# A change to a kernel

A Trainium2 kernel in Tile. Each change is traced through the code before it is run; then its result is given, and at the end why.

## The inputs

From the reference program:

~~~python
D_MODEL = 1024
BATCH = 1
SEQ = 128
DEPTH = 1
DEC_BATCH = 1
DEC_SEQ = 2048
PAST_LEN = 128
GRID_W = 64
D_MIX = D_MODEL
D_CONV = D_MIX // 2
D_MLSTM = D_MIX - D_CONV
N_HEADS = 4
HEAD_DIM = D_MLSTM // N_HEADS
N_GATES = 4 * N_HEADS
D_IN = 3 * D_CONV + 4 * D_MLSTM + N_GATES
D_FF = ((8 * D_MODEL // 3 + 127) // 128) * 128
CHUNK = 128
EPS = 1e-6
kernel_name = 'hymba_conv_mlstm_diffusion_step'
_drawn_inputs = setup_inputs
def setup_inputs(seed: int = 0) -> dict:
    key = jax.random.key(seed)
    ks = jax.random.split(key, 24)
    nrm = lambda k, shape, scale: scale * jax.random.normal(k, shape, jnp.float32)
    forget_bias = jnp.linspace(3.0, 6.0, N_HEADS)
    gate_offset = jnp.zeros((4, N_HEADS), jnp.float32).at[1].set(forget_bias).at[3].set(forget_bias)
    return {
        'x_prompt': nrm(ks[0], (BATCH, SEQ, D_MODEL), 1.0),
        'x_sample': nrm(ks[1], (DEC_BATCH, DEC_SEQ, D_MODEL), 1.0),
        'state_C': nrm(ks[2], (DEC_BATCH, DEPTH, 2, N_HEADS, HEAD_DIM, HEAD_DIM), 0.5),
        'state_n': nrm(ks[3], (DEC_BATCH, DEPTH, 2, N_HEADS, HEAD_DIM), 0.5),
        'state_m': nrm(ks[4], (DEC_BATCH, DEPTH, 2, N_HEADS), 1.0),
        'c': nrm(ks[5], (DEC_BATCH, D_MODEL), 1.0),
        'c_ctx': nrm(ks[6], (D_MODEL,), 1.0),
        'w_mod': nrm(ks[7], (DEPTH, D_MODEL, 6 * D_MODEL), D_MODEL ** -0.5),
        'b_mod': nrm(ks[8], (DEPTH, 6 * D_MODEL), 0.02),
        'norm1': 1.0 + nrm(ks[9], (DEPTH, D_MODEL), 0.02),
        'w_in': nrm(ks[10], (DEPTH, D_MODEL, D_IN), D_MODEL ** -0.5),
        'b_gate': gate_offset + nrm(ks[11], (DEPTH, 4, N_HEADS), 0.1),
        'conv_sc_w': nrm(ks[12], (DEPTH, 3, D_CONV), 3 ** -0.5),
        'conv_sc_b': nrm(ks[13], (DEPTH, D_CONV), 0.02),
        'mh_norm': 1.0 + nrm(ks[14], (DEPTH, D_MLSTM), 0.02),
        'w_out': nrm(ks[15], (DEPTH, D_MIX, D_MODEL), D_MIX ** -0.5),
        'norm2': 1.0 + nrm(ks[16], (DEPTH, D_MODEL), 0.02),
        'w_up': nrm(ks[17], (DEPTH, D_MODEL, 2 * D_FF), D_MODEL ** -0.5),
        'conv_ffn_w': nrm(ks[18], (DEPTH, 3, 2 * D_FF), 3 ** -0.5),
        'conv_ffn_b': nrm(ks[19], (DEPTH, 2 * D_FF), 0.02),
        'w_down': nrm(ks[20], (DEPTH, D_FF, D_MODEL), D_FF ** -0.5),
        'final_norm': 1.0 + nrm(ks[21], (D_MODEL,), 0.02),
    }
def setup_inputs(seed=0):
    import zlib
    import numpy as np
    out = dict(_drawn_inputs(seed))
    spreads = {}
    factors = {'state_C': 8.0,
     'state_n': 8.0,
     'state_m': 8.0,
     'conv_sc_b': 6.361,
     'mh_norm': 8.0,
     'norm2': 5.013,
     'conv_ffn_b': 6.142,
     'final_norm': 2.752}
    for name, (base, spread) in spreads.items():
        noise = np.random.default_rng([zlib.crc32(name.encode()), seed]).standard_normal(out[name].shape)
        drawn = base * np.exp(spread * noise) if base else spread * noise
        out[name] = __import__('jax').numpy.asarray(drawn.astype(out[name].dtype))
    for name, factor in factors.items():
        out[name] = (out[name] * factor).astype(out[name].dtype)
    return out
~~~

## The kernel

This version passes the check below. Parts that the changes do not touch are left out, as marked.

~~~python
from contextlib import ExitStack
from itertools import chain, count, islice
import numpy as np
import concourse.bass as bass
import concourse.tile as tile
from concourse import mybir
from concourse._compat import with_exitstack
F32 = mybir.dt.float32
F32R = mybir.dt.float32r
AF = mybir.ActivationFunctionType
ALU = mybir.AluOpType
AX = mybir.AxisListType
PSUM = bass.MemoryType.PSUM
DRAM = bass.MemoryType.DRAM
P = 128
D = 1024
KT = 8
NCH = 17
T = NCH * P
NL = 16
H = 4
# ... lines 22 to 24 left out
NB = 272
EPS = 1e-6
QS = 128 ** -0.5
NEG = -1.0e30
WN = 1056
BL = [(i, min(384, T - i)) for i in range(0, T, 384)]
NU = 1088
HALF = ((0, 288, 2), (1152, 512, 1))
SW = 2304
BA = (0, 1, 2)
BB = (3, 4, 5)
def bc(ap, shape):
    return ap.to_broadcast(shape)
def chunks(b):
    t0, n = BL[b]
    return range(t0 // P, (t0 + n) // P)
def spans(t0, t1):
    return [(a, b, v) for a, b, v in ((t0, min(t1, P), 0), (max(t0, P), t1, 1)) if a < b]
@with_exitstack
def hymba_kernel(ctx: ExitStack, tc: tile.TileContext, I, O):
    nc = tc.nc
    V, S, G, PE, Q = nc.vector, nc.scalar, nc.gpsimd, nc.tensor, nc.sync
    dr = ctx.enter_context(tc.tile_pool(name="dr", bufs=1, space=DRAM))
    cst = ctx.enter_context(tc.tile_pool(name="cst", bufs=1))
    pst = ctx.enter_context(tc.tile_pool(name="pst", bufs=1, space=PSUM))
    kD = dr.tile([H, P, T], F32, name="kD")
    qD = dr.tile([H, P, T], F32, name="qD")
    oD = dr.tile([H, P, T], F32, name="oD")
# ... lines 53 to 73 left out
    modT = cst.tile([P, 48, 2], F32, name="modT")
    ab = cst.tile([P, 2, KT, 2], F32, name="ab")
# ... lines 76 to 80 left out
    def run(g, side=None, every=1):
        for i, _ in enumerate(g):
            if side and i % every == 0:
                next(side, None)
    pin = tc.keep_in_program_order
    def in_order(first):
        behind = {}
        for i in nc.cur_bb.bb.instructions[first:]:
            if i.engine in behind:
                tc.add_manual_dep(i, behind[i.engine].name, mybir.DependencyInfo(
# ... lines 91 to 96 left out
    def load_w(src, n=1024):
        return split_w(get_w(src, n), n)
    def split_w(st, n=1024):
        wh = wp.tile([P, WN], F32R, name="wh")
        S.activation(wh[:, :n], st[:, :n], AF.Copy)
# ... lines 102 to 105 left out
    def affine(n, k0, k1):
        s0 = 8 if n == 0 else 32
        V.scalar_tensor_tensor(ab[:, n, k0:k1], modT[:, s0 + k0:s0 + k1, :], 1.0,
                               bc(nrm[:, n, k0:k1, None], [P, k1 - k0, 2]), op0=ALU.add, op1=ALU.mult)
    def inv_rms(ss, n, r):
# ... lines 111 to 115 left out
        for i0, i1, w in ((0, n // P, P), (n // P, nch, n % P)):
            if i0 < i1 and w:
                V.tensor_scalar(r[:w, i0:i1], ps[:w, i0:i1], 1.0 / D, EPS, op0=ALU.mult, op1=ALU.add)
                G.tensor_tensor(r[:w, i0:i1], r[:w, i0:i1], mhalf[:w, i0:i1], op=ALU.pow)
    def spread(r, n):
        ps = pst.tile([P, 512], F32, name="st")
        for i in range((n + P - 1) // P):
            w = min(P, n - i * P)
            PE.matmul(ps[:, i * P:i * P + w], bc(r[:w, i:i + 1], [w, P]), ident[:w, :w], start=True, stop=True)
        return ps
    def load_x(b, src, pool, name, bufs):
        t0, n = BL[b]
        xt = []
        for kh in range(2):
            x = pool.tile([P, 4, 384], F32, name=name, bufs=bufs)
            Q.dma_start(x[:, :, :n], src[4 * kh:4 * kh + 4, :, t0:t0 + n].rearrange("k p t -> p k t"))
            xt.append(x)
        return xt
    def rcol(b):
        t0, n = BL[b]
        return rc[:, t0 // P:(t0 + n) // P]
    def squares(b, xt):
        n = BL[b][1]
        ss = ssp.tile([P, 384], F32, name="ss")
        for k in range(KT):
            x = xt[k // 4][:, k % 4, :n]
# ... lines 142 to 148 left out
    def apply(b, xt, norm):
        t0, n = BL[b]
        rb = spread(rcol(b), n)
        hH, hL = h_pair()
        sh = 0 if norm == 0 else 24
        for k in range(KT):
            x = xt[k // 4][:, k % 4]
            for a, e, v in spans(t0, t0 + n):
                a, e = a - t0, e - t0
                V.scalar_tensor_tensor(x[:, a:e], x[:, a:e], ab[:, norm, k, v:v + 1], rb[:, a:e],
                                       op0=ALU.mult, op1=ALU.mult)
                sv = modT[:, sh + k, v:v + 1]
                if k % 2 == 0:
                    S.activation(hH[:, k, a:e], x[:, a:e], AF.Identity, bias=sv)
                    V.scalar_tensor_tensor(hL[:, k, a:e], x[:, a:e], sv, hH[:, k, a:e].bitcast(F32),
                                           op0=ALU.add, op1=ALU.subtract)
                else:
                    S.activation(x[:, a:e], x[:, a:e], AF.Identity, bias=sv)
                    S.activation(hH[:, k, a:e], x[:, a:e], AF.Copy)
                    G.tensor_sub(hL[:, k, a:e], x[:, a:e], hH[:, k, a:e].bitcast(F32))
        return hH, hL
    def h_pair():
        pool = hps[next(turn) % 3]
        return [pool.tile([P, KT, 384], F32R, name=n) for n in ("hH", "hL")]
    def make_h(b, src, norm):
        return apply(b, load_x(b, src, xp, "xt", 2), norm)
    def acc_tile():
        return pas[next(accs) % len(pas)].tile([P, 512], F32, name="acc")
    def gemm(w, h, n):
        (wh, wl), (hH, hL) = w, h
        acc = acc_tile()
        for k in range(KT):
# ... lines 181 to 183 left out
            PE.matmul(acc[:, :n], w_l, hH[:, k, :n], start=False, stop=(k == KT - 1))
        return acc
    ORDER = (6, 0, 1, 5, 2, 4, 3)
    def pieces(hf, q):
        t0, nb, _ = HALF[hf]
        if hf == 0:
            return (t0 + 2 * nb * q, t0 + 2 * nb * q + nb), nb, lambda kk: ((4 * q + kk) * nb, (4 * q + kk + 1) * nb)
        w = nb // 2
        return (t0 + w * q, t0 + w * q + nb), w, lambda kk: (kk * nb + q * w, kk * nb + (q + 1) * w)
    def sums(hf, pool, qs=range(2), direct=()):
        for q in qs:
            ts, w, cols_of = pieces(hf, q)
            nb = HALF[hf][1]
            h0, o = (ts[0], 0) if hf == 0 else (HALF[hf][0], ts[0] - HALF[hf][0])
            rb = pool.tile([P, 576], F32, name="rb", bufs=1)
            for i, s in enumerate(ts):
                ps = pst.tile([P, 512], F32, name="st")
                for c in range(s // P, (s + w - 1) // P + 1):
                    a, e = max(s, c * P), min(s + w, (c + 1) * P)
                    PE.matmul(ps[:, a - s:e - s], bc(rc[:, c:c + 1], [P, P]), ident[:, a - c * P:e - c * P],
                              start=True, stop=True)
                S.activation(rb[:, i * w:(i + 1) * w], ps[:, :w], AF.Copy)
            def load(kk):
                f = pool.tile([P, SW], F32, name="F", bufs=2)
                for i, k in ((4, kk + 4), (6, kk)):
# ... lines 209 to 227 stand in the diff
                G.tensor_sub(f[:, 2], f[:, 5], f[:, 7])
                V.tensor_sub(f[:, 3], f[:, 4], f[:, 1])
                c0, c1 = cols_of(kk)
                for i in direct:
# ... lines 232 to 242 stand in the diff
    def split(hf, i):
        put_f(get_f(hf, i), hf, i)
    def get_f(hf, i, parts=range(2)):
        f = fpool.tile([P, SW], F32, name="F", bufs=2)
        w = 2 * HALF[hf][1] * HALF[hf][2]
        o, n = parts[0] * w, len(parts) * w
        Q.dma_start(f[:, :n], tDs[hf][i, :, o:o + n])
        return f
    def put_f(f, hf, i, parts=range(2)):
        w = 2 * HALF[hf][1] * HALF[hf][2]
        o = parts[0] * w
        th, tl = slots[i]
        for p in parts:
            q = slice(p * w, (p + 1) * w)
            x = f[:, p * w - o:(p + 1) * w - o]
            S.activation(th[:, q], x, AF.Copy)
            V.tensor_sub(tl[:, q], x, th[:, q].bitcast(F32))
    def get_up(j):
        st = fp.tile([P, 2, 1024], F32, name="st", bufs=2)
        for m in range(2):
            Q.dma_start(st[:, m], I["w_up"][m * FT + j])
        return st
    def weights(st):
        a11, a12, a21, a22 = (st[:, m, k:k + 512] for m in range(2) for k in (0, 512))
        s = fp.tile([P, 512], F32, name="s", bufs=1)
        def part(a, on_pool):
            wh = fp.tile([P, 512], F32R, name="wh", bufs=3)
            wl = fp.tile([P, 512], F32R, name="wl", bufs=3)
            S.activation(wh, a, AF.Copy)
# ... lines 272 to 280 left out
    def stages(st):
        for hf in range(2):
            for j in range(FT):
                for i, w in enumerate(weights(st if hf + j == 0 else get_up(j))):
# ... lines 285 to 287 left out
    with ExitStack() as ph1:
        wp = ph1.enter_context(tc.tile_pool(name="wp", bufs=4))
        xp = ph1.enter_context(tc.tile_pool(name="xp", bufs=2))
        pas = [ph1.enter_context(tc.tile_pool(name="pa", bufs=2, space=PSUM))]
        sqp = ph1.enter_context(tc.tile_pool(name="sqp", bufs=2))
        rp = ph1.enter_context(tc.tile_pool(name="rp", bufs=6))
# ... lines 294 to 296 left out
        rq = ph0.enter_context(tc.tile_pool(name="rq", bufs=2))
        phr = ExitStack()
        gp = phr.enter_context(tc.tile_pool(name="gp", bufs=1, side="right"))
        php = ExitStack()
        pas.append(php.enter_context(tc.tile_pool(name="pa1", bufs=2, space=PSUM)))
# ... lines 302 to 307 left out
        def load_vg(j):
            return [load_w(I["w_vg"][j, kk], WN) for kk in range(2)]
        def vg(blocks, hs, ws):
            for b in blocks:
                hH, hL = hs[b]
                for j in range(2):
                    for c in chunks(b):
                        o = c * P - BL[b][0]
                        acc = acc_tile()
                        for k in range(KT):
                            w_h, w_l = (x[:, (k % 4) * 264:(k % 4 + 1) * 264] for x in ws[2 * j + k // 4])
                            a_h, a_l = hH[:, k, o:o + P], hL[:, k, o:o + P]
# ... lines 320 to 326 stand in the diff
                        V.tensor_add(gates[:, c, j * 8:(j + 1) * 8], acc[:, 256:264],
                                     bgate[:, j * 8:(j + 1) * 8])
                        yield
        def head(w, b, h, hs, dst, func, scale):
            t0, n = BL[b]
            acc = gemm(w, hs[b], n)
            r = rp.tile([P, 384], F32, name="row")
            S.activation(r[:, :n], acc[:, :n], func, scale=scale)
            if func == AF.Sigmoid:
                S.activation(r[:, :n], r[:, :n], AF.Copy, scale=mhn[:, h:h + 1])
            Q.dma_start(dst[h][:, t0:t0 + n], r[:, :n])
        def heads(blocks, hs, w0, dst, func, scale, by_block=False):
            if by_block:
                ws = [load_w(I["w_in"][w0 + h]) for h in range(H)]
                for b in blocks:
                    for h in range(H):
                        head(ws[h], b, h, hs, dst, func, scale)
                        yield
                return
            for h in range(H):
                w = load_w(I["w_in"][w0 + h])
# ... lines 348 to 357 stand in the diff
                    Q.dma_start(yD[m][:, t0:t0 + n], yr[:, :n])
                stores.clear()
            def get():
                for src in islice(todo, 1):
                    got.append(get_w(src))
            def split():
                if got:
                    ws.append(split_w(got.pop(0)))
            for m in range(4):
                wc, wx, wb = ws[:3]
# ... lines 368 to 376 stand in the diff
                    if j < 2:
# ... lines 378 to 384 stand in the diff
                    S.activation(yr[:, :n], cr[:, :n], AF.Identity, bias=scw[:, m, 3:4], scale=scw[:, m, 1:2])
                    for s0, s1, v in spans(t0, t0 + n):
                        w = GW if v else P
                        uu = cr[:, s0 - t0:s1 - t0].rearrange("p (r w) -> p r w", w=w)
                        yy = yr[:, s0 - t0:s1 - t0].rearrange("p (r w) -> p r w", w=w)
                        V.scalar_tensor_tensor(yy[:, :, 1:], uu[:, :, :w - 1], scw[:, m, 0:1],
                                               yy[:, :, 1:], op0=ALU.mult, op1=ALU.add)
                        V.scalar_tensor_tensor(yy[:, :, :w - 1], uu[:, :, 1:], scw[:, m, 2:3],
# ... lines 393 to 401 stand in the diff
                    if j == 0:
# ... lines 403 to 410 stand in the diff
            r = rc[:, BL[grp[0]][0] // P:sum(BL[grp[-1]]) // P]
            ps = pst.tile([P, 512], F32, name="st")
            cols = [(ss, o) for b, ss in zip(grp, sss) for o in range(0, BL[b][1], P)]
            for i, (ss, o) in enumerate(cols):
                PE.matmul(ps[:, i:i + 1], ss[:, o:o + P], ones[:, 0:1], start=True, stop=True)
# ... lines 416 to 458 stand in the diff
                    _, m, b = steps[k]
                    t0, n = BL[b]
                    xr = rp.tile([P, 384], F32, name="row")
                    Q.dma_start(xr[:, :n], I["x"][m][:, t0:t0 + n])
                    rows.append(xr)
            def close(b, m, xr):
                t0, n = BL[b]
                Q.dma_start(xD[m][:, t0:t0 + n], xr[:, :n])
                if m == 0:
                    second = b in grps[1]
                    sq = sss[b] = (rq if second else ssp).tile([P, 384], F32, name="cr" if second else "ss")
                else:
                    sq = sqp.tile([P, 384], F32, name="sq")
                S.activation(sq[:, :n], xr[:, :n], AF.Square)
                return b, m, sq
            def add(b, m, sq):
# ... lines 475 to 489 stand in the diff
                if len(behind) > 1:
                    squared.append(close(*behind.pop(0)))
                if k + 4 < len(steps):
                    if k % 4 < 2:
                        got.append(get_w(I["w_out"][steps[k - k % 4 + 4 + k % 4][1]]))
# ... lines 495 to 521 stand in the diff
            def mod_pe(mt):
                st = stp.tile([P, 1024], F32, name="wm", bufs=5)
                Q.dma_start(st, I["w_mod"][mt])
                ps = acc_tile()
                for k in range(KT):
                    PE.matmul(ps[:, :P], st[:, k * P:(k + 1) * P], bc(csil[:, k, None, :], [P, 64, 2]),
                              start=(k == 0), stop=(k == KT - 1))
                V.tensor_scalar(modT[:, mt, :], ps[:, :2], bmod[:, mt:mt + 1], None, op0=ALU.add)
            def mods(k0, k1):
# ... lines 531 to 534 left out
            Q.dma_start(bmod, I["b_mod"])
            mod_pe(8)
            Q.dma_start(nrm, I["norms"])
            mod_pe(0)
            affine(0, 0, 1)
            Q.dma_start(ident, I["ident"])
            mods(1, 2)
            xs = {3: load_x(3, I["x"], xp, "xt", 2)}
            ss = squares(3, xs[3])
            mods(2, 4)
            ws = load_vg(0)
            inv_rms(ss, 384, rcol(3))
            mods(4, 8)
            hs[3] = apply(3, xs[3], 0)
            ws += load_vg(1)
            Q.dma_start(bgate, I["b_gate"].to_broadcast([P, 16]))
            cB = stp.tile([P, 2, 1024], F32, name="cB")
            def late():
                Q.dma_start(scw, I["conv_sc_w"])
                Q.dma_start(mhn, I["mh_norm"])
                Q.dma_start(maskN, I["maskN"])
                Q.dma_start(fw, I["conv_ffn"])
                Q.dma_start(cB.rearrange("p v f -> p (v f)"), I["cr"].to_broadcast([P, 2048]))
                S.activation(cB, cB, AF.Silu)
            def mod_dve():
                for mt in range(16, 48):
                    st = stp.tile([P, 1024], F32, name="wm", bufs=5)
                    Q.dma_start(st, I["w_modr"][mt - 16])
                    t = stp.tile([P, 2], F32, name="mt", bufs=2)
                    for v in range(2):
                        jk = pm.tile([P, 2, 512], F32, name="y")
                        V.scalar_tensor_tensor(jk.rearrange("p a b -> p (a b)"), st, 1.0, cB[:, v], op0=ALU.mult, op1=ALU.mult,
                                               accum_out=t[:, v:v + 1])
                    V.tensor_scalar(modT[:, mt, :], t, bmod[:, mt:mt + 1], None, op0=ALU.add)
                    if mt == 39:
                        affine(1, 0, KT)
                    yield
            def prep(b):
                xs[b] = load_x(b, I["x"], stp, "xs", 4)
                ss = squares(b, xs[b])
                yield
                inv_rms(ss, BL[b][1], rcol(b))
                yield
                hs[b] = apply(b, xs[b], 0)
                yield
            def first_stats(mod):
                for b in BA:
                    ss = squares(b, load_x(b, I["x"], xp, "xt", 2))
                    yield
                    yield from islice(mod, 3)
                    inv_rms(ss, BL[b][1], rcol(b))
                    yield
            def down_sums():
                n = KH * P // 2
                todo = [(m, q) for m in range(4) for q in range(2)]
                def load(m, q):
                    t = []
                    for mm, oo in ((m + 4, (n * 2, 0)), (m, (0, n * 2))):
                        x = stp.tile([P, 4, 384], F32, name="xs", bufs=4).rearrange("p a b -> p (a b)")
                        for i, o in enumerate(oo):
                            y = x[:, i * n:(i + 1) * n]
                            pin(Q.dma_start(y, I["w_down"][mm][:, o + q * n:o + (q + 1) * n]))
                            t.append(y)
                    return t
                t = load(*todo[0])
                yield
                for k, (m, q) in enumerate(todo):
                    nt = load(*todo[k + 1]) if k < 7 else None
# ... lines 603 to 610 left out
                    for i, x in enumerate((a22, a11, a21, a12)):
                        Q.dma_start(wsD[i, m][:, q * n:(q + 1) * n], x)
                    t = nt
            late()
            mod = mod_dve()
            side = chain(first_stats(mod), mod, down_sums())
            run(vg((3,), hs, ws), prep(4))
            run(vg((4,), hs, ws), prep(5))
            run(vg((5,), hs, ws))
            run(heads(BB, hs, 16, kD, AF.Copy, 1.0), side)
            run(heads(BB, hs, 12, qD, AF.Copy, QS), side)
            run(shortconv(BB, hs), side)
            go = heads(BB, hs, 20, oD, AF.Sigmoid, 1.0, by_block=True)
            for b in BA:
                run(islice(go, 4), side)
                hs[b] = make_h(b, I["x"], 0)
            run(side)
        ml = phr.enter_context(tc.tile_pool(name="ml", bufs=1, side="right"))
        WG, EM, AC = range(3)
        def row_scans(ls, ir, groups, m_in, dst):
            b = gt.tile([P, P], F32, name="rb")
# ... lines 632 to 666 left out
        def gate_phase():
# ... lines 668 to 683 left out
                ps = pm.tile([P, 512], F32, name="S")
# ... lines 685 to 690 left out
                ps = pm.tile([P, 512], F32, name="S")
# ... lines 692 to 707 left out
                ps = pm.tile([P, 512], F32, name="S")
# ... lines 709 to 713 left out
            o, dec, _ = yield from row_scans(ls, ir, [(0, 64), (64, 128)], lat_m, nD[H:])
            yield
            cols = ml.tile([P, 3, P], F32, name="cols")
            ps = pm.tile([P, 512], F32, name="S")
# ... lines 718 to 720 left out
            ps = pm.tile([P, 512], F32, name="S")
            PE.matmul(ps[:, :P], bc(dec[:, 0:1], [P, P]), ident, start=True, stop=True)
            decB = ml.tile([P, P], F32, name="decB")
# ... lines 724 to 732 left out
                ps = pm.tile([P, 512], F32, name="S")
# ... lines 734 to 738 left out
            o2, _, nl2 = yield from row_scans(ls2, ir2, [(0, 4), (32, 36)], ctx_m, nD[:H])
# ... lines 740 to 748 left out
            return cols, colc, decB
# ... lines 750 to 752 left out
        def load2(pool, name, src, c, hp, bufs=3):
# ... lines 754 to 760 left out
        class Sums:
            def __init__(self, c, hp):
                self.c, self.hp = c, hp
            def load(self):
                self.k2, self.v2 = load2(ml, "k2", kD, self.c + 1, self.hp), load_v(self.c + 1, self.hp)
            def first(self):
                c, hp = self.c, self.hp
                wg = colsel(colc if c < 0 else cols, WG, max(c, 0), hp)
                ps = pm.tile([P, 512], F32, name="S")
# ... lines 770 to 772 left out
                S.activation(self.kT, ps[:, :256], AF.Copy)
                self.vw = ms.tile([P, 2, 2, 129], F32, name="vw", bufs=3)
                V.tensor_tensor(self.vw, bc(self.v2[:, :, None, :], [P, 2, 2, 129]),
                                bc(wg[:, :, :, None], [P, 2, 2, 129]), op=ALU.mult)
            def second(self):
# ... lines 778 to 782 left out
                if c < 0:
                    so = ml.tile([P, 2, 2, 129], F32, name="sb", bufs=4)
                    S.activation(so.rearrange("p h d n -> p h (d n)"), pk[:, :, :258], AF.Copy)
                    Q.dma_start(O["s"][:, 2 * hp:2 * hp + 2], so)
                    return
                sb = sbs[hp]
                S.activation(sb[:, :, 0, :], pk[:, :, :129], AF.Copy)
                if c:
                    nsb = ml.tile([P, 2, 2, 129], F32, name="sb", bufs=4)
                    for h in range(2):
                        r = 64 + c * 4 + 2 * hp + h
                        V.scalar_tensor_tensor(nsb[:, h, 1, :], sb[:, h, 1, :], decB[:, r:r + 1],
                                               pk[:, h, 129:258], op0=ALU.mult, op1=ALU.add)
                    sbs[hp] = nsb
                Q.dma_start(sD[hp, c], sb)
        class Mix:
            def __init__(self, c, hp):
                self.c, self.hp = c, hp
                self.cols = colc if c < 0 else cols
            def load(self):
                c, hp = self.c, self.hp
                self.k2, self.v2 = load2(ml, "k2", kD, c + 1, hp), load_v(c + 1, hp)
                self.q2 = load2(mb, "q2", qD, c + 1, hp)
                if c >= 0:
                    self.sb = ml.tile([P, 2, 2, 129], F32, name="sb", bufs=4)
                    Q.dma_start(self.sb, sD[hp, c])
            def rows(self):
# ... lines 810 to 814 left out
            def mask(self):
                W = self.R[:, :, 0]
                G.tensor_add(W, W, bc(maskN[:, None], [P, 2, 2, P]))
            def exps(self):
                c, hp, W = self.c, self.hp, self.R[:, :, 0]
                acol = colsel(self.cols, AC, max(c, 0), hp)
                for h in range(2):
                    for d in range(2):
                        S.activation(W[:, h, d], W[:, h, d], AF.Exp, bias=acol[:, h, d:d + 1])
            def scores(self):
                self.psS = pm.tile([P, 512], F32, name="S")
                for h in range(2):
                    PE.matmul(self.psS[:, h * P:(h + 1) * P], self.k2[:, h], self.q2[:, h], start=True, stop=True)
            def queries(self):
                if self.c >= 0:
                    Z = self.R[:, :, 1]
                    V.tensor_tensor(Z, Z, bc(self.q2[:, :, None, :], [P, 2, 2, P]), op=ALU.mult)
            def weigh(self):
                W = self.R[:, :, 0]
                V.tensor_tensor(W, bc(self.psS[:, :256].rearrange("p (h t) -> p h t", h=2)[:, :, None, :],
                                      [P, 2, 2, P]), W, op=ALU.mult)
            def out(self):
                c, sf = self.c, sfs[self.hp]
                self.y = y = pm.tile([P, 2, 512], F32, name="y", bufs=2)
                for h in range(2):
                    for d in range(2):
                        o = y[:, h, d * 129:(d + 1) * 129]
                        if c >= 0:
                            PE.matmul(o, self.R[:, h, 1, d], sf[:, h] if d == 0 else self.sb[:, h, 1],
# ... lines 844 to 855 stand in the diff
                V.scalar_tensor_tensor(den, yv[:, :, :, 128], -1.0, den, op0=ALU.mult, op1=ALU.max)
                V.reciprocal(den, den)
            def heads(self):
                yv, den = self.yv, self.den
                hv = self.hv = mb.tile([P, 2, P], F32, name="hv", bufs=4)
                ss = self.ss = mb.tile([P, 2], F32, name="hss", bufs=2)
                sj = mb.tile([P, P], F32, name="sj", bufs=2)
                for h in range(2):
                    S.activation(hv[:, h], yv[:, h, 0, :P], AF.Copy, scale=den[:, h, 0:1])
                for h in range(2):
                    V.scalar_tensor_tensor(hv[:, h], yv[:, h, 1, :P], den[:, h, 1:2], hv[:, h],
# ... lines 867 to 872 stand in the diff
                G.tensor_tensor(ss, ss, mhalf[:, :2], op=ALU.pow)
            def scale(self):
                for h in range(2):
                    S.activation(self.hv[:, h], self.hv[:, h], AF.Copy, scale=self.ss[:, h:h + 1])
            def gate(self):
                self.o2 = load2(mb, "o2", oD, self.c + 1, self.hp, 5)
            def turn(self):
                self.psT = pst.tile([P, 512], F32, name="st")
                for h in range(2):
                    PE.transpose(self.psT[:, h * P:(h + 1) * P], self.hv[:, h], ident)
            def third(self):
                o2 = self.o2
                V.tensor_tensor(o2, self.psT[:, :256].rearrange("p (h t) -> p h t", h=2), o2, op=ALU.mult)
            def last(self):
                hp, t0 = self.hp, (self.c + 1) * P
                Q.dma_start(yD[4 + 2 * hp:6 + 2 * hp, :, t0:t0 + P].rearrange("h d t -> d h t"), self.o2)
                if hp:
                    done.add(self.c + 1)
        def weave(units, fill, rate, stages):
            n = len(units)
            for i in range(-max(k for k, _ in stages), n + 4):
# ... lines 894 to 896 left out
                if -1 <= i < n + 3:
                    for _ in range(int((i + 2) * rate) - int((i + 1) * rate)):
                        next(fill, None)
        run(vg(BA, hs, load_vg(0) + load_vg(1)))
        with tc.tile_pool(name="gt", bufs=1, side="right") as gt:
            gph = gate_phase()
            kh = heads(BA, hs, 16, kD, AF.Copy, 1.0)
            while True:
                try:
                    next(gph)
                except StopIteration as e:
                    cols, colc, decB = e.value
                    break
                next(kh, None)
                next(kh, None)
            run(kh)
        php.close()
        del pas[1]
        pm = phr.enter_context(tc.tile_pool(name="pm1", bufs=1, space=PSUM))
        sbs, sfs = [], []
        for hp in range(2):
            sb = ml.tile([P, 2, 2, 129], F32, name="sb", bufs=4)
            Q.dma_start(sb[:, :, 1, :], I["state"][:, 1, 2 * hp:2 * hp + 2, :])
            sbs.append(sb)
            sf = ml.tile([P, 2, 129], F32, name=f"sf{hp}")
            Q.dma_start(sf, I["state"][:, 0, 2 * hp:2 * hp + 2, :])
# ... lines 923 to 960 stand in the diff
    cur = {}
    def load_u(x, g, p, c, j, half):
        a, e = CK[c]
        t0 = (2 * g + p) * PN + half * NB
        x = x[:, :(e - a) * NB]
        Q.dma_start(x.rearrange("p (j t) -> p j t", t=NB),
                    uD[j * KH + a:j * KH + e, :, t0:t0 + NB].rearrange("j p t -> p j t"))
        return x
    def first_forms():
        for cs_ in (((0, 0), (0, 1)), ((0, 2), (1, 0))):
            f, o = fpool.tile([P, SW], F32, name="F", bufs=2), 0
# ... lines 972 to 975 left out
    with ph2:
# ... lines 977 to 979 left out
        slots.update({i: slot(i, "left") for i in ORDER[2:]})
        def conv(hf, j, ra, rg):
            n, r0 = NU, hf * GW
            t2 = up.tile([P, 2, NU], F32, name="tt", bufs=1)
            def tap(o, i, w):
                V.scalar_tensor_tensor(o, i, w, o, op0=ALU.mult, op1=ALU.add)
            for h, raw in ((0, ra), (1, rg)):
# ... lines 987 to 989 left out
                S.activation(t[:, :n], raw[:, r0:r0 + n], AF.Identity, bias=bb, scale=w1)
# ... lines 991 to 1007 left out
        side = sums(1, fpool)
        cv = iter(())
        while ahead:
            nxt = next(prods, None)
            if nxt:
                ahead.append(nxt)
            hf, j, i, (wh, wl) = ahead.pop(0)
            if i == 0:
                bank = {}
                raw = [up.tile([P, NU + GW], F32, name=f"raw{m}") for m in range(2)]
                _, nb, npair = HALF[hf]
# ... lines 1019 to 1024 left out
            if late and i == 4:
                late.pop()()
# ... lines 1027 to 1031 left out
            for p in range(npair):
# ... lines 1033 to 1035 left out
                for kk in range(4):
                    c0 = (4 * p + kk) * nb
                    rh, rl = (t[:, c0:c0 + nb] for t in slots[ORDER[i]])
                    w = slice(kk * P, (kk + 1) * P)
                    PE.matmul(acc, wh[:, w], rh, start=(kk == 0 and i in (0, 1, 5)), stop=False, skip_group_check=True)
                    PE.matmul(acc, wh[:, w], rl, start=False, stop=False, skip_group_check=True)
                    PE.matmul(acc, wl[:, w], rh, start=False, stop=(kk == 3), skip_group_check=True)
                if i < 3:
# ... lines 1044 to 1046 left out
                    S.activation(cp[i, p], acc, AF.Copy)
# ... lines 1048 to 1050 left out
                if other is None:
                    S.activation(dst, acc, AF.Copy)
# ... lines 1053 to 1056 left out
            next(cv, None)
            if i == 6:
                for _ in cv:
                    pass
                cv = conv(hf, j, *raw)
                if not hf:
                    next(side, None)
    with ExitStack() as ph3:
        def right(name, bufs=1):
            return ph3.enter_context(tc.tile_pool(name=name, bufs=bufs, side="right"))
        dw, bslot = [right("dw0", 2)], [[right(f"db0{c}") for c in range(3)]]
        bslot += [[right(f"db{i}{c}") for c in range(3)] for i in (1, 2)]
        dw += [right("dw1", 2), right("dw2", 2)]
        db = right("db")
        wturn, bturn = count(), count()
        pd = ph3.enter_context(tc.tile_pool(name="pd", bufs=6, space=PSUM))
        def weights_d(i, m):
# ... lines 1074 to 1076 left out
            ws, pool = [], dw[next(wturn) % 3]
# ... lines 1078 to 1113 left out
        nb.append([parts(cur[1, c], c) for c in range(3)])
        phu.close()
        dp = ph3.enter_context(tc.tile_pool(name="dp", bufs=2))
        outs, ss = {}, {}
# ... lines 1118 to 1138 left out
        def finish(g, p, half, outs, ss):
# ... lines 1140 to 1142 left out
            rb = spread(r, NB)
# ... lines 1144 to 1148 left out
        def blocks(m, p):
            return [outs[mm, p][:, h * NB:(h + 1) * NB] for mm in (m, m + 4) for h in range(2)]
        SEQ = ((0, 0), (0, 1), (1, 0), (1, 1), (2, 0), (3, 0), (2, 1), (3, 1))
        after = iter(())
        for g in range(2):
            for i in range(7):
                ws, bs = {0: nw}, nb
                nxt = (g, i + 1) if i < 6 else (g + 1, 0) if g == 0 else None
                nb, pend = [[], []], []
                for k, (m, p) in enumerate(SEQ):
# ... lines 1159 to 1175 left out
                    if i == 0:
                        outs[m, p] = dp.tile([P, PN], F32, name="top", bufs=10)
# ... lines 1178 to 1180 left out
                    else:
                        if i == 2:
                            outs[m + 4, p] = dp.tile([P, PN], F32, name="bot", bufs=9)
# ... lines 1184 to 1214 left out
_SHAPES = {"y": (KT, P, T), "s": (P, H, 2, 129), "m": (2, H)}
# ... lines 1216 to 1238 left out
        "w_in": tiles(np.concatenate([w[:, :2560], w[:, 3072:3584]], 1)),
# ... lines 1240 to 1246 left out
        "w_out": tiles(w_out[0]),
# ... lines 1248 to 1251 left out
def kernel(**inputs):
# ... lines 1253 to 1259 left out
    outs = {k: nc.dram_tensor(f"out_{k}", s, F32, kind="ExternalOutput").ap() for k, s in _SHAPES.items()}
# ... lines 1261 to 1272 left out
~~~

## The check

Each version is built for the chip and then run in the instruction-level simulator with its race detector on. The run must end, and the outputs must be finite and agree with the reference within bounds. A version can fail by a data race, a semaphore race, a deadlock, NaN or inf, wrong values, a read of memory that it has not written, or a refusal by the build. The simulator fills memory that was never written with NaN and refuses most reads of bytes that still belong to an earlier tile. Tile gives a tile its slot at its first write; tiles of one tag take their slots in the order in which the code first writes them, while other ready work may be reordered; a deadlock over slots is found when the kernel is built.

## Change 1, to the kernel above

~~~diff
--- before.py
+++ after.py
@@ -209,19 +209,20 @@
                     Q.dma_start(f[:, i * w:(i + 2) * w].rearrange("p (b t) -> p b t", b=2),
                                 xD[k][:, h0:h0 + 2 * nb].rearrange("p (b t) -> p b t", b=2)[:, :, o:o + w])
                 return f
-            nf = load(0)
+            fs = [load(0), load(1)]
             yield
             for kk in range(4):
-                f = nf
-                if kk < 3:
-                    nf = load(kk + 1)
-                for i, k in ((4, kk + 4), (6, kk)):
-                    x = f[:, i * w:(i + 2) * w]
-                    for i0, n, v in ((0, P, 0), (P, 2 * w - P, 1)) if ts[0] == 0 else ((0, 2 * w, 1),):
-                        e = i0 + n
-                        V.scalar_tensor_tensor(x[:, i0:e], x[:, i0:e], ab[:, 1, k, v:v + 1], rb[:, i0:e],
-                                               op0=ALU.mult, op1=ALU.mult)
-                        S.activation(x[:, i0:e], x[:, i0:e], AF.Identity, bias=modT[:, 24 + k, v:v + 1])
+                f = fs.pop(0)
+                x = f[:, 4 * w:8 * w].rearrange("p (a t) -> p a t", a=2)
+                V.tensor_tensor(x, x, bc(rb[:, None, :2 * w], [P, 2, 2 * w]), op=ALU.mult)
+                for i, k in enumerate((kk + 4, kk)):
+                    for a, e, v in spans(ts[0], ts[0] + 2 * w):
+                        a, e = a - ts[0], e - ts[0]
+                        S.activation(x[:, i, a:e], x[:, i, a:e], AF.Identity, bias=modT[:, 24 + k, v:v + 1],
+                                     scale=ab[:, 1, k, v:v + 1])
+                if kk in (1, 2):
+                    fs.append(load(kk + 1))
+                yield
                 f = f[:, :8 * w].rearrange("p (i t) -> p i t", t=w)
                 V.tensor_sub(f[:, 0], f[:, 7], f[:, 6])
                 V.tensor_sub(f[:, 1], f[:, 5], f[:, 0])
@@ -232,11 +233,9 @@
                     th, tl = slots[i]
                     S.activation(th[:, c0:c1], f[:, i], AF.Copy)
                     V.tensor_sub(tl[:, c0:c1], f[:, i], th[:, c0:c1].bitcast(F32))
-                yield
                 i0, i1 = int(0 in direct), 7 - int(6 in direct)
                 Q.dma_start(tDs[hf][i0:i1, :, c0:c1].rearrange("i p t -> p i t"), f[:, i0:i1])
-                if kk < 3:
-                    yield
+                yield
     def slot(i, side):
         pool = ph2.enter_context(tc.tile_pool(name=f"t{i}", bufs=1, side=side))
         return [pool.tile([P, SW], F32R, name=n) for n in ("tH", "tL")]
@@ -320,7 +319,7 @@
                             PE.matmul(acc[:, :264], a_h, w_h, start=(k == 0), stop=False)
                             PE.matmul(acc[:, :264], a_h, w_l, start=False, stop=False)
                             PE.matmul(acc[:, :264], a_l, w_h, start=False, stop=(k == KT - 1))
-                        r = rq.tile([P, 2, 129], F32, name="rv", bufs=4)
+                        r = rp.tile([P, 384], F32, name="row")[:, :258].rearrange("p (h d) -> p h d", h=2)
                         G.memset(r[:, :, 128:129], 1.0)
                         S.activation(r[:, :, :P], acc[:, :256].rearrange("p (h d) -> p h d", h=2), AF.Copy)
                         Q.dma_start(vD[c][:, 2 * j:2 * j + 2], r)
@@ -348,10 +347,13 @@
                 for b in blocks:
                     head(w, b, h, hs, dst, func, scale)
                     yield
-        def shortconv(blocks, hs, then=None, more=(), ws=None):
+        def first_w(blocks):
+            return [load_w(I["w_in"][o]) for o in (4, 8, 0)]
+        def shortconv(blocks, hs, more=(), ws=None, hook=None):
             todo = chain((I["w_in"][o + m] for m in range(4) for o in (4, 8, 0)), more)
-            ws = [] if ws is None else ws
-            ws += [load_w(next(todo)) for _ in range(3)]
+            ws = first_w(blocks) if ws is None else ws
+            todo = islice(todo, 3, None)
+            hook = hook or (lambda late=False: None)
             got, stores = [], []
             def store():
                 for m, t0, n, yr in stores:
@@ -368,9 +370,8 @@
                 del ws[:3]
                 for j, b in enumerate(blocks):
                     t0, n = BL[b]
+                    hook()
                     store()
-                    if then and m == 3 and j:
-                        then(j - 1, 0)
                     acc = gemm(wc, hs[b], n)
                     cr = rq.tile([P, 384], F32, name="cr")
                     S.activation(cr[:, :n], acc[:, :n], AF.Copy)
@@ -378,7 +379,9 @@
                         get()
                     else:
                         split()
-                    yield
+                    hook(True)
+                    yield
+                    hook()
                     acc = gemm(wx, hs[b], n)
                     V.tensor_tensor(cr[:, :n], acc[:, :n], cr[:, :n], op=ALU.mult)
                     yr = rq.tile([P, 384], F32, name="yr")
@@ -393,9 +396,9 @@
                                                yy[:, :, :w - 1], op0=ALU.mult, op1=ALU.add)
                     if j == 2:
                         split()
-                    if then and m == 3 and j:
-                        then(j - 1, 1)
-                    yield
+                    hook(True)
+                    yield
+                    hook()
                     acc = gemm(wb, hs[b], n)
                     V.tensor_tensor(yr[:, :n], acc[:, :n], yr[:, :n], op=ALU.mult)
                     stores.append((m, t0, n, yr))
@@ -403,8 +406,7 @@
                         split()
                     elif j == 1:
                         get()
-                    if then and m == 3 and j:
-                        then(j - 1, 2)
+                    hook(True)
                     yield
             store()
         def stats(grp, sss):
@@ -416,43 +418,39 @@
             V.tensor_scalar(r, ps[:, :len(cols)], 1.0 / D, EPS, op0=ALU.mult, op1=ALU.add)
             G.tensor_tensor(r, r, bc(mhalf[:, 0:1], [P, len(cols)]), op=ALU.pow)
         done, early = set(), {}
-        def get_y(b):
-            assert done >= set(chunks(b))
-            t0, n = BL[b]
-            yts = []
-            for kh in range(2):
-                yt = xp.tile([P, 4, 384], F32, name="xt")
+        class Feed:
+            def __init__(self, grps):
+                self.step, self.plan, self.yt = 0, {}, {}
+                for g, (a, b) in enumerate(grps):
+                    for b_, at in ((a, ((-8, 0, self.load, 0), (-8, 0, self.load, 1), (-6, 1, self.lead, 0),
+                                        (-5, 0, self.trail, range(3)), (-5, 1, self.lead, 1),
+                                        (-4, 0, self.trail, range(3, 6)), (-3, 0, self.trail, range(6, 8)))),
+                                   (b, ((-3, 0, self.load, 0), (-2, 0, self.load, 1), (-2, 1, self.lead, 0),
+                                        (-1, 0, self.trail, range(3)), (-1, 1, self.lead, 1),
+                                        (0, 0, self.trail, range(3, 6)), (1, 0, self.trail, range(6, 8))))):
+                        for k, late, f, arg in at:
+                            self.plan.setdefault((36 + 16 * g + k, late), []).append((f, b_, arg))
+            def __call__(self, late=False):
+                for f, b, arg in self.plan.get((self.step, int(late)), ()):
+                    f(b, arg)
+                self.step += late
+            def load(self, b, kh):
+                assert done >= set(chunks(b))
+                t0, n = BL[b]
+                yt = self.yt[b, kh] = xp.tile([P, 4, 384], F32, name="xt")
                 Q.dma_start(yt[:, :, :n], yD[4 * kh:4 * kh + 4, :, t0:t0 + n].rearrange("k p t -> p k t"))
-                yts.append(yt)
-            return yts
-        def split_y(b, yts, kh):
-            n = BL[b][1]
-            if kh == 0:
-                early[b] = h_pair()
-            yH, yL = early[b]
-            for k in range(4):
-                S.activation(yH[:, 4 * kh + k, :n], yts[kh][:, k, :n], AF.Copy)
-                V.tensor_sub(yL[:, 4 * kh + k, :n], yts[kh][:, k, :n], yH[:, 4 * kh + k, :n].bitcast(F32))
-        held_y = {}
-        def load_y(b, step):
-            if step == 0:
-                held_y[b] = get_y(b)
-                if b:
-                    next(outs)
-            else:
-                split_y(b, held_y[b], step - 1)
-        def next_y(grp, ready):
-            for b, may in zip(grp, ready):
-                while not done >= set(chunks(b)):
-                    yield
-                yts = get_y(b)
-                yield
-                for kh in range(2):
-                    while not may():
-                        yield
-                    split_y(b, yts, kh)
-                    yield
-        def out_proj(grps, defer, ws):
+            def lead(self, b, kh):
+                n = BL[b][1]
+                if kh == 0:
+                    early[b] = h_pair()
+                for k in range(4):
+                    S.activation(early[b][0][:, 4 * kh + k, :n], self.yt[b, kh][:, k, :n], AF.Copy)
+            def trail(self, b, ks):
+                n = BL[b][1]
+                yH, yL = early[b]
+                for k in ks:
+                    V.tensor_sub(yL[:, k, :n], self.yt[b, k // 4][:, k % 4, :n], yH[:, k, :n].bitcast(F32))
+        def out_proj(grps, defer, ws, hook):
             steps = [(g, m, b) for g, grp in enumerate(grps) for mp in range(0, KT, 2) for b in grp for m in (mp, mp + 1)]
             def load_r(k):
                 if k < len(steps):
@@ -475,15 +473,13 @@
                 n = BL[b][1]
                 if m:
                     V.tensor_add(sss[b][:, :n], sss[b][:, :n], sq[:, :n])
-            rows, got, behind, squared, held, sss, past = [], [], [], [], [], {}, set()
+            rows, got, behind, squared, held, sss = [], [], [], [], [], {}
             for k in range(2):
                 load_r(k)
-            ny = iter(())
             yield
             for k, (g, m, b) in enumerate(steps):
                 grp, (t0, n) = grps[g], BL[b]
-                if k % 16 == 0 and g + 1 < len(grps):
-                    ny = next_y(grps[g + 1], (lambda: True, lambda b=grp[0]: (b, KT - 1) in past))
+                hook()
                 load_r(k + 2)
                 while squared:
                     add(*squared.pop())
@@ -495,27 +491,24 @@
                     else:
                         ws.append(split_w(got.pop(0)))
                 w, xr = ws[m % 2], rows.pop(0)
-                if k % 16 >= 5:
-                    next(ny, None)
                 acc = gemm(w, early[b], n)
                 if k % 4 == 3:
                     del ws[:2]
-                if held and k == held[0] + 5:
+                if held and k == held[0] + 4:
                     stats(held[1], [sss[b] for b in held[1]])
                     held = []
                 for a, e, v in spans(t0, t0 + n):
                     a, e = a - t0, e - t0
                     V.scalar_tensor_tensor(xr[:, a:e], acc[:, a:e], modT[:, 16 + m, v:v + 1], xr[:, a:e],
                                            op0=ALU.mult, op1=ALU.add)
-                past.add((b, m))
                 behind.append((b, m, xr))
                 if k % 16 == 15:
-                    run(ny)
                     held = [k, grp]
                 if k == len(steps) - 1:
                     for x in squared + [close(*x) for x in behind]:
                         add(*x)
                     defer.append(lambda: stats(grp, [sss[b] for b in grp]))
+                hook(True)
                 yield
         hs = {}
         with tc.tile_pool(name="start", bufs=1, side="right") as stp:
@@ -844,12 +837,7 @@
                                       start=True, stop=False)
                         PE.matmul(o, self.R[:, h, 0, d], self.v2[:, h], start=c < 0, stop=True)
             def denom(self):
-                c, hp, sf = self.c, self.hp, sfs[self.hp]
-                if 0 <= c < NL - 1:
-                    for h in range(2):
-                        r = c * 4 + 2 * hp + h
-                        V.scalar_tensor_tensor(sf[:, h], sf[:, h], decB[:, r:r + 1], self.sb[:, h, 0],
-                                               op0=ALU.mult, op1=ALU.add)
+                c, hp = self.c, self.hp
                 yv = self.yv = self.y[:, :, :258].rearrange("p h (d n) -> p h d n", d=2)
                 den = self.den = mb.tile([P, 2, 2], F32, name="den", bufs=2)
                 V.tensor_tensor(den, yv[:, :, :, 128], colsel(self.cols, EM, max(c, 0), hp), op=ALU.max)
@@ -867,6 +855,13 @@
                                            op0=ALU.mult, op1=ALU.add)
                 for h in range(2):
                     S.activation(sj, hv[:, h], AF.Square, scale=QS, accum_out=ss[:, h:h + 1])
+            def state(self):
+                c, hp, sf = self.c, self.hp, sfs[self.hp]
+                if 0 <= c < NL - 1:
+                    for h in range(2):
+                        r = c * 4 + 2 * hp + h
+                        V.scalar_tensor_tensor(sf[:, h], sf[:, h], decB[:, r:r + 1], self.sb[:, h, 0],
+                                               op0=ALU.mult, op1=ALU.add)
             def norm(self):
                 ss = self.ss
                 G.tensor_scalar(ss, ss, EPS, None, op0=ALU.add)
@@ -923,38 +918,44 @@
             sfs.append(sf)
         late = []
         wo = []
-        outs = out_proj(((0, 1), (2, 3), (4, 5)), late, wo)
-        fill = chain(heads(BA, hs, 12, qD, AF.Copy, QS), heads(BA, hs, 20, oD, AF.Sigmoid, 1.0))
+        grps = ((0, 1), (2, 3), (4, 5))
+        feed = Feed(grps)
+        outs = out_proj(grps, late, wo, feed)
+        feed.plan.setdefault((33, 0), []).append((lambda *_: next(outs), None, None))
+        og = heads(BA, hs, 20, oD, AF.Sigmoid, 1.0)
+        def ahead_w():
+            wo.extend(first_w(BA))
+            return
+            yield
+        fill = chain(heads(BA, hs, 12, qD, AF.Copy, QS), islice(og, 10), ahead_w(), og)
         with tc.tile_pool(name="ms", bufs=1, side="right") as ms:
             weave([Sums(c, hp) for c in range(NL - 1, -2, -1) for hp in range(2)], fill, 0.65,
                   ((-2, "second"), (0, "first"), (2, "load")))
         run(fill)
-        fill = chain(shortconv(BA, hs, load_y, [I["w_out"][m] for m in range(2)], wo), islice(outs, 37))
+        fill = chain(shortconv(BA, hs, [I["w_out"][m] for m in range(2)], wo, feed), outs)
         mb = phr.enter_context(tc.tile_pool(name="mb", bufs=1, side="right"))
         first = len(nc.cur_bb.bb.instructions)
         weave([Mix(c, hp) for c in range(-1, NL) for hp in range(2)], fill, 1.6,
               ((2, "load"), (2, "rows"), (-2, "gate"), (-4, "last"), (1, "mask"),
                (-1, "out"), (0, "scores"), (-3, "turn"), (0, "queries"), (-2, "norm"), (-1, "denom"), (0, "weigh"),
-               (-3, "third"), (-1, "heads"), (-2, "scale"), (1, "exps")))
+               (-3, "third"), (-1, "heads"), (-1, "state"), (-2, "scale"), (1, "exps")))
         phr.close()
+        def until(k, side):
+            while feed.step < 36 + k:
+                next(fill)
+                next(side, None)
+            run(side)
         fpool = phf.enter_context(tc.tile_pool(name="fpool", bufs=1, side="right"))
-        slots = {6: slot(6, "right")}
-        side = sums(0, fpool, (0,), (6,))
-        for _ in fill:
-            next(side, None)
+        slots = {i: slot(i, "right") for i in (6, 0)}
+        until(36, sums(0, fpool, (0,), (6, 0)))
+        run(islice(fill, 1))
         ph0.close()
-        slots[0] = slot(0, "right")
         fp = ph2.enter_context(tc.tile_pool(name="fp", bufs=1, side="right"))
         st = get_up(0)
-        for _ in chain(side, sums(0, fpool, (1,), (6, 0))):
-            run(islice(outs, 1))
-        f = get_f(0, 0, (0,))
-        run(islice(outs, 1))
-        put_f(f, 0, 0, (0,))
-        run(islice(outs, 1))
+        until(46, sums(0, fpool, (1,), (6, 0)))
         prods = stages(st)
         ahead = [next(prods) for _ in range(2)]
-        run(outs)
+        run(fill)
         in_order(first)
     CK = ((0, 4), (4, 8), (8, KH))
     PN = 2 * NB
~~~

### Trace

1. Hunks in order.
 - `sums`: two loads are prefetched (`fs = [load(0), load(1)]`, tag F, 2 slots). One `tensor_tensor` by `rb`, then activations with `scale=ab`, and one more yield.
 - `vg`: `r` moves from `rq` "rv" to `rp` "row".
 - `shortconv`: `then` becomes `hook`, and the weights come through `first_w`.
 - `get_y`, `split_y`, `load_y` and `next_y` become `Feed`, with a plan keyed by step (tags xt, hH/hL; DRAM `yD`).
 - `out_proj`: takes the hook, and stats move to `held[0] + 4`.
 - `Mix.state`: split from `denom`.
 - Driver: `ahead_w`, `until`, and slots 6 and 0 both opened before `ph0.close()`.

2. `sums`, hf 0, q 0: w = 288, so `f[:, 4*w:8*w]` is columns 1152 to 2304, exactly SW. `rb[:, None, :2 * w]` is 576 wide, and its tile has 576. `spans(0, 576)` gives (0,128,0) and (128,576,1). For q 1 it gives only (576,1152,1). For hf 1 w = 256 and every column has v = 1. Index 0 of `x` holds k = kk+4, as `load` puts it at i = 4. The result is (x·rb)·ab + mod, the old formula reordered. Scale and bias are [P,1] SBUF operands, which the ScalarE page allows.

3. Could the F slots block? load(0) and load(1) fill both. load(2) comes at kk = 1, after F0's `Q.dma_start(tDs...)` is in the code; load(3) comes at kk = 2, after F1's. Each waits only on earlier code. There are now 9 yields per q, 18 in all for hf 1. Its driver calls `next(side, None)` once per j in half 0, and FT is 2816/128 = 22, so it finishes.

4. `vg`: `[:, :258]` split with h = 2 gives [P,2,129]. The memset covers column 128 and the activation 0 to 127, so the DMA reads only written elements. This closes.

5. Space: fpool is 2·9216 + 2304 = 20736 bytes and the two slots 36864, together 57600 on the right before `ph0.close()`. At the start phase the passing version held there wm 20480, cB 8192 and xs 24576 (53248), and in `rq` the rv tiles, 4·1032 = 4128, now gone. That is 57376 before `gates`, `mt` and `bgate`; `gates`, at least 17·16·4 = 1088 bytes, carries it past 57600. The other printed phase-1 pools are open in both cases, so no new peak is seen.

6. `first_w` and `ahead_w`: `islice(og, 10)` stops inside head 3, whose weights hold one of four wh slots. The three new loads take slots of heads 0 to 2, already used. `islice(todo, 3, None)` skips sources 4, 8, 0 for m = 0, those loaded. `wo` holds three pairs before `shortconv` starts, since `run(fill)` precedes it. This closes.

7. Feed's steps: each unit of `shortconv` calls `hook()` and then `hook(True)`, and only the latter raises `step`. Three units per block and three blocks in BA give 9 steps per m. So m = 0 is steps 0–8, m = 3 is steps 27–35, and `out_proj` starts at 36. The plan for group 0, block 0 is `(-8, 0, self.load, 0), (-8, 0, self.load, 1)`, which is step 28.

8. Does the assert at step 28 hold? Step 28 runs on the 29th `next(fill)`. With `int((i + 2) * rate)` at 1.6 that is i = 17. Chunk 2 with hp 1 is unit 5, and its "last" at −4 falls at i = 9. So `done` holds chunks 0 to 2 and the assert passes.

9. Who writes what that load reads? `yD[4 * kh:4 * kh + 4, :, t0:t0 + n]` with kh = 0 and b = 0 is yD[0..3], tokens 0–383. Rows 4–7 come from `Mix.last`; rows 0–3 come from `store()`, called at the top of each j. For m = 3:
 - step 27 (j = 0): `store()` writes only m = 2, block 2;
 - step 28: `hook()` issues the load;
 - step 29: `stores.append((m, t0, n, yr))` for m = 3, block 0;
 - step 30 (j = 1): `hook()`, then `store()` writes yD[3], tokens 0–383.

 The load precedes the only store of yD[3] for those tokens in program order. The BB pass wrote blocks 3–5 only. Tile orders the later store behind this read as a write after a read, so nothing brings the value forward. The removed code ran `store()` at j = 1 and then `then(j - 1, 0)`, after that write.

10. Block 1 shows the same order: its kh = 0 load is step 33, where `hook()` stands before `store()`. The pending (3, block 1) row is written only after the load is issued.

11. What follows from the early read: 384 columns of `yt[:, 3]` come from DRAM bytes never written. `lead(0, 0)` at the end of step 30 copies them to `early[0][0][:, 3]`, `trail` subtracts them, and every `gemm(w, early[b], n)` contracts over k = 3. The simulator's fill there is NaN, so the values would not be finite either.

12. Remaining places. xt slots: yt(0,0) is last read at step 32 and replaced at 33; yt(0,1) is last read at 33 and replaced at 34. h pairs: six earlier calls, so `early[0]` takes the pool of hs[0], last read at step 29, and `early[3]` at step 50 follows `early[0]`'s last use at step 49. `Mix.state` runs after "out" of the same unit, and the same hp's next "out" is two turns later. `next(outs)` at (33, 0) only issues two row loads. These close.

13. Weighing: the load at step 28 is certain on every schedule, because program order fixes it and the dependency tracking keeps it. It is ordered, so it is not a race, and all waits can be met. The forecast is a read of `yD` bytes never written, met first at the load; NaN further on is the same fault's consequence and the nearest alternative label.

Verdict before the run: it reads memory that it has not written, or goes out of bounds (chance of passing: 4 in 100).

### Result

The version produced NaN or inf.

~~~text
NonfiniteError: yD_69 has 49152 nan elements, 25%
~~~

## Trying a fix

Trace steps 9 to 11 found this fault. The load tile holds 4·128·384 = 196608 elements; 49152 = 128·384 is yD[3], exactly the reported 25%. Repair must put both blocks' loads after `store()`; block 0 also needs step 30, block 1 already has step 33.

~~~diff
--- before.py
+++ after.py
@@ -371,6 +371,6 @@
                 for j, b in enumerate(blocks):
                     t0, n = BL[b]
+                    store()
                     hook()
-                    store()
                     acc = gemm(wc, hs[b], n)
                     cr = rq.tile([P, 384], F32, name="cr")
@@ -423,5 +423,5 @@
                 self.step, self.plan, self.yt = 0, {}, {}
                 for g, (a, b) in enumerate(grps):
-                    for b_, at in ((a, ((-8, 0, self.load, 0), (-8, 0, self.load, 1), (-6, 1, self.lead, 0),
+                    for b_, at in ((a, ((-6, 0, self.load, 0), (-6, 0, self.load, 1), (-6, 1, self.lead, 0),
                                         (-5, 0, self.trail, range(3)), (-5, 1, self.lead, 1),
                                         (-4, 0, self.trail, range(3, 6)), (-3, 0, self.trail, range(6, 8)))),
~~~

At step 30 `store()` writes block 0's yD[3] before both loads, and `lead` follows at that step's `hook(True)`. At step 33 block 1's store precedes its load. Later groups load at 46 and 62, after the previous xt reads at 37 and 53. No tile is added. A fault hidden behind the NaN, such as a race or wrong values in the reordered `sums` or `state`, remains the main risk. Chance of passing: 85 in 100.

The patched version passed the check.

The run confirms the order for both blocks; no run tested the swap or the move alone, and the patched version was not run on a chip. The patch cures the fault. "must put both blocks' loads after `store()`" is too wide: half 1 reads rows 4–7, which `Mix.last` writes. Moving it too, in all three groups, gives up two steps of its early load. The printed code shows no other place to mend.

## Why change 1 failed

The deciding rule is the code's own order: Tile keeps a read before a write that the program places after it, so a deferred store cannot feed a load issued earlier. The NaN fill comes from the check's description. Before the change, `store()` at the top of j = 1 preceded `then(j - 1, 0)`, which protected this load. A chip would be harmed too, by the code: it would use stale DRAM bytes (not run).

The trace in hindsight. The class that the forecast put first was the unwritten read, whereas the check reported NaN. Step 9 decided the case and step 10 found the second block. Step 13 is false in "NaN further on": the message names `yD` itself and fits the load's size, so NaN was likely reported at that load.
Step 8 leaned on left-out lines of `weave`, and step 5 on a `gates` size whose allocation is not printed. The patched version's pass bears out the places that step 12 cleared, with block 0's loads two steps later.

To carry over. When a load is rescheduled by step numbers around stores that are deferred to a later step, list for each row the step that issues its store, and place the load after that store, also when both stand in one step.
